# A change to a kernel

A Trainium2 kernel in raw Bass. Each change is traced through the code before it is run; then its result is given, and at the end why.

## The inputs

From the reference program:

~~~python
D_MODEL = 1024
BATCH = 1
SEQ = 128
DEPTH = 1
DEC_BATCH = 1
DEC_SEQ = 512
PAST_LEN = 128
GRID_W = 64
HEAD_DIM = 64
N_HEADS = 12
N_KV_HEADS = 4
GQA_GROUP = N_HEADS // N_KV_HEADS
ATTN_DIM = N_HEADS * HEAD_DIM
KV_DIM = N_KV_HEADS * HEAD_DIM
F_GROUPS = 4
F_HD = 64
F_DIM = F_GROUPS * F_HD
MIX_DIM = F_DIM + ATTN_DIM
IN_DIM = F_DIM + ATTN_DIM + 2 * KV_DIM
WINDOW = 128
Q_BLOCK = 128
ROPE_THETA = 10000.0
N_EXPERTS = 64
TOP_K = 8
N_EXPERT_GROUPS = 8
TOPK_GROUPS = 4
EXPERT_DIM = 256
SHARED_DIM = 256
ROUTED_SCALE = 2.5
MOE_BLOCK = 128
EPS = 1e-6
kernel_name = 'hybrid_fourier_swa_moe_diffusion_step'
_drawn_inputs = setup_inputs
def setup_inputs(seed: int = 0) -> dict:
    key = jax.random.key(seed)
    ks = jax.random.split(key, 24)
    f32 = jnp.float32
    def nrm(k, shape, scale):
        return jax.random.normal(k, shape, f32) * scale
    D = D_MODEL
    return {
        'x_prompt': nrm(ks[0], (BATCH, SEQ, D), 1.0),
        'x_sample': nrm(ks[1], (DEC_BATCH, DEC_SEQ, D), 1.0),
        'cache_k': nrm(ks[2], (DEC_BATCH, DEPTH, PAST_LEN, N_KV_HEADS, HEAD_DIM), 1.0),
        'cache_v': nrm(ks[3], (DEC_BATCH, DEPTH, PAST_LEN, N_KV_HEADS, HEAD_DIM), 1.0),
        'c': nrm(ks[4], (DEC_BATCH, D), 1.0),
        'c_ctx': nrm(ks[5], (D,), 1.0),
        'w_mod': nrm(ks[6], (DEPTH, D, 6 * D), 0.5 * D ** -0.5),
        'b_mod': nrm(ks[7], (DEPTH, 6 * D), 0.02),
        'norm1': 1.0 + nrm(ks[8], (DEPTH, D), 0.05),
        'w_in': nrm(ks[9], (DEPTH, D, IN_DIM), D ** -0.5),
        'w_fourier': nrm(ks[10], (DEPTH, F_GROUPS, F_HD, F_HD), F_HD ** -0.5),
        'sink': nrm(ks[11], (DEPTH, N_HEADS), 0.5),
        'w_out': nrm(ks[12], (DEPTH, MIX_DIM, D), MIX_DIM ** -0.5),
        'norm2': 1.0 + nrm(ks[13], (DEPTH, D), 0.05),
        'w_router': nrm(ks[14], (DEPTH, D, N_EXPERTS), D ** -0.5),
        'router_bias': nrm(ks[15], (DEPTH, N_EXPERTS), 0.01),
        'w_gate': nrm(ks[16], (DEPTH, N_EXPERTS, D, EXPERT_DIM), D ** -0.5),
        'w_up': nrm(ks[17], (DEPTH, N_EXPERTS, D, EXPERT_DIM), D ** -0.5),
        'w_down': nrm(ks[18], (DEPTH, N_EXPERTS, EXPERT_DIM, D), EXPERT_DIM ** -0.5),
        'ws_gate': nrm(ks[19], (DEPTH, D, SHARED_DIM), D ** -0.5),
        'ws_up': nrm(ks[20], (DEPTH, D, SHARED_DIM), D ** -0.5),
        'ws_down': nrm(ks[21], (DEPTH, SHARED_DIM, D), SHARED_DIM ** -0.5),
        'norm_f': 1.0 + nrm(ks[22], (D,), 0.05),
    }
def setup_inputs(seed=0):
    import zlib
    import numpy as np
    out = dict(_drawn_inputs(seed))
    spreads = {}
    factors = {'sink': 8.0}
    for name, (base, spread) in spreads.items():
        noise = np.random.default_rng([zlib.crc32(name.encode()), seed]).standard_normal(out[name].shape)
        drawn = base * np.exp(spread * noise) if base else spread * noise
        out[name] = __import__('jax').numpy.asarray(drawn.astype(out[name].dtype))
    for name, factor in factors.items():
        out[name] = (out[name] * factor).astype(out[name].dtype)
    return out
~~~

## The kernel

This version passes the check below. Parts that the changes do not touch are left out, as marked.

~~~python
from contextlib import ExitStack
import numpy as np
import concourse.bass as bass
from concourse import mybir
F32 = mybir.dt.float32
BF16 = mybir.dt.bfloat16
I32 = mybir.dt.int32
U32 = mybir.dt.uint32
ALU = mybir.AluOpType
ACT = mybir.ActivationFunctionType
AX = mybir.AxisListType.X
P = 128
D = 1024
KD = D // P
LAT = 4
T = 1 + LAT
NTOK = T * P
HD = 64
NH = 12
NKV = 4
FD = 256
PROJ = 1536
E = 64
TOPK = 8
F = 256
EPS = 1e-6
SCALE = HD ** -0.5
NEG = -1e30
ROUTED = 2.5
R = 32
FIXED = 3
UNITS = (4,) * FIXED + (5,) * 6 + (4,) * 15 + (3,) * 22 + (2,) * 18
ORDER = tuple(range(FIXED)) + tuple(FIXED + (i // 2 if i % 2 == 0 else E - FIXED - 1 - i // 2) for i in range(E - FIXED))
FIRST = tuple(sum(UNITS[r] for r in ORDER[:n]) for n in range(E))
TILES = tuple((n, u) for n, r in enumerate(ORDER) for u in range(UNITS[r]))
NQ = len(TILES) // 4
LAST = tuple((FIRST[n] + UNITS[r] - 1) // 4 for n, r in enumerate(ORDER))
XGROUPS = 14
XBLK = 4 * XGROUPS
NT = NQ + XBLK
SLOTS = 5
NROW = NTOK * TOPK
SLOT = 6144
LATER = 2 * KD
C_ID, C_ONE, C_IOTA, C_VT, C_KEY, C_PERM, C_COL, C_N = 0, 128, 256, 384, 392, 456, 520, 524
# ... lines 46 to 89 left out
def build(nc, x_prompt, x_sample, cache_k, cache_v, c, c_ctx, w_mod, b_mod, norm1, w_in, w_fourier, sink,
# ... lines 91 to 93 left out
    with ctx:
        def sb(name, shape, dt=F32):
            return ctx.enter_context(nc.sbuf_tensor(name, shape, dt))
        def sem(name):
            return ctx.enter_context(nc.semaphore(name))
        h2_dram = nc.dram_tensor("h2_rows", (NTOK, D), F32, kind="Internal").ap()
        y_dram = nc.dram_tensor("expert_rows", (NROW, D), F32, kind="Internal").ap()
        mod_dram = nc.dram_tensor("mod_rows", (6, 2, D), F32, kind="Internal").ap()
        ring = sb("ring", [P, 4 * SLOT])
        xs = sb("xs", [P, T, D])
        reg_h = sb("reg_h", [P, 5120])
        reg_p = sb("reg_p", [P, 7680])
        reg_b = sb("reg_b", [P, 6144])
        reg_y = sb("reg_y", [P, 2560])
        def view(reg, off, *dims):
            n = int(np.prod(dims))
            v = reg[:, off:off + n]
            if len(dims) == 2:
                v = v.rearrange("p (a b) -> p a b", a=dims[0])
            if len(dims) == 3:
                v = v.rearrange("p (a b c) -> p a b c", a=dims[0], b=dims[1])
            return v
        def slot(s):
            return s * SLOT
        def keys_of(t):
            if t == 0:
                return [5], 1
            if t == LAT:
                return [4, 2, 3], 3
            return list(range(max(0, t - 2), t + 1)) + [4], 1 if t == 1 else 0
# ... lines 124 to 130 left out
        mix_t = view(reg_h, 0, KD, NTOK)
        u_sb = view(reg_p, 0, T, FD)
        v_sb = view(reg_p, 1280, T + 1, FD)
        q_t = view(reg_p, 2816, T, 6, P)
        k_t = view(reg_b, 0, 2, 6 * P)
        y_cs = [view(reg_b, 1536, 2, 512), view(ring, s3 + 2048, 2, 512)]
# ... lines 137 to 149 left out
        nfbc = view(reg_b, 2048, D)
        h2t = view(reg_p, 0, KD, NTOK)
        eq_ke = view(reg_p, 5120, TOPK, E)
        a_oh = [view(reg_p, 5632, TOPK, P), view(reg_b, 5120, TOPK, P)]
        eq_tmp = view(reg_p, 6656, TOPK, E)
        x2_tmp = view(reg_p, 5632, D)
        up_early, up_late = view(reg_h, 0, 2, F), view(reg_b, 3072, 2, F)
        sh_out = view(reg_h, 2048, 2, D)
# ... lines 158 to 165 left out
        def shared_rows(t):
            return sh_out[:, 1 if t == T - 1 else t % 2, :]
# ... lines 168 to 174 left out
        b_rows = reg_b[0:12, 5376:5888]
        n1_rows = reg_p[0:KD, 7168:7296]
        n1col = sb("n1col", [P, KD])
        sh1 = sb("sh1", [P, KD, 2])
        a1 = sb("a1", [P, KD, 2])
        mod_rows = [view(reg_p, 6656, 512), view(reg_p, 7168, 512), view(reg_b, 5376, 512)]
        pieces = [view(ring, slot(2), 2048), view(ring, slot(2) + 2048, 2048), view(ring, slot(2) + 4096, 2048),
                  view(ring, s3 + 2048, 2048), view(ring, s3 + 4096, 2048), view(reg_b, 0, 2048), view(reg_b, 2048, 2048),
                  view(reg_p, 2816, 2048)]
        nsink = sb("nsink", [P, NH])
        psink = sb("psink", [P, NH])
        sink_in = sb("sink_in", [P, NH])
        ssq = sb("ssq", [P, 3 * T])
        rstd = sb("rstd", [P, 3 * T])
        negm = sb("negm", [P, 2, 6])
        rsum = sb("rsum", [P, 2, 6])
        den = sb("den", [P, 2, 6])
        wr = view(reg_y, 2048, KD, E)
        rbias = sb("rbias", [P, E])
        sig = view(reg_p, 7168, T, E)
        sc = view(reg_p, 7584, E)
        g8 = view(reg_p, 7488, 8, 8)
        gsc = sb("gsc", [P, 8])
        top = sb("top", [P, 8])
        topi = sb("topi", [P, 8], U32)
        gif = sb("gif", [P, 8])
        geq = view(reg_p, 7552, 8, 4)
        gpen = sb("gpen", [P, 8])
        eif = sb("eif", [P, T, TOPK])
# ... lines 204 to 213 left out
        row_f = view(reg_b, 5064, T, TOPK)
        eps = sb("eps", [P, 1])
        tripf = reg_b[0:1, 4896:4896 + XGROUPS]
        tripn = sb("tripn", [1, 1])
# ... lines 218 to 220 left out
        key_row, key_col = view(reg_b, 3584, E), expert_cols[:, 0:1]
        count = view(reg_b, 3648, E)
        beats = sb("beats", [E, E], BF16)
        by_rank = view(reg_b, 3712, 3, E)
# ... lines 225 to 228 left out
        row_i = sb("row_i", [P, NT], U32)
        tok_i = sb("tok_i", [P, NT], U32)
        gate_s = view(reg_p, 7168, NT)
        tokc = sb("tokc", [P, 2], U32)
        rowc = sb("rowc", [P, 2], U32)
        bank = [ctx.enter_context(nc.psum_tensor(f"bank{i}", [P, 512], F32)) for i in range(8)]
        s_c = sem("conditions_in")
        s_small = sem("small_inputs_in")
        s_x = sem("tokens_in")
        s_late = sem("attention_inputs_in")
        s_wf = sem("fourier_weights_in")
        s_late2 = sem("router_inputs_in")
        s_ring = [sem(f"ring_slot{i}_in") for i in range(4)]
        s_ac = sem("act_chain")
        s_dv = sem("dve_chain")
        s_cexp = sem("c_exp")
        s_silu = sem("silu_c_ready")
        s_piece = [sem(f"mod_piece_in{i}") for i in range(8)]
        s_win = [sem(f"projection_weights_in{i}") for i in range(4)]
# ... lines 248 to 257 left out
        s_g2 = sem("g2_rows_in")
        s_ssq = sem("square_sums")
        s_std = sem("std")
        s_xh = sem("xhat_ready")
        s_tr = sem("xhat_transposed")
# ... lines 263 to 360 left out
        def later_piece(i):
            return pieces[i % 4], s_piece[i % 4], 16 * (i // 4 + 2)
        def arrived(eng, what, n):
            eng.wait_ge(s_ring[where[what, n]], 16 * nth[what, n])
        SHARED = 2
        homes = (view(ring, slot(3), SLOT), view(ring, slot(0), SLOT), view(ring, slot(1), SLOT), view(ring, slot(2), SLOT),
                 view(reg_p, 0, SLOT))
        def gate_up_in(n):
            return s_gu[n % SLOTS], 32 * (n // SLOTS + 1)
        def down_in(n):
            return s_dn[n % SLOTS], 16 * (n // SLOTS + 1)
        def at_least(eng, s, value):
            if not isinstance(value, int) or value > 0:
                eng.wait_ge(s, value)
        def w_gu(home):
            return home[:, 0:4096].rearrange("p (w k f) -> p k w f", w=2, k=KD)
        def w_dn(home):
            return home[:, 4096:SLOT].rearrange("p (k n) -> p k n", k=2)
# ... lines 379 to 386 left out
        @block.sync
        def _(sp):
            sp.dma_start(cv[:, 0, :], c_ctx.rearrange("(p k) -> p k", p=P)).then_inc(s_c, 16)
            sp.dma_start(cv[:, 1, :], c[0].rearrange("(p k) -> p k", p=P)).then_inc(s_c, 16)
            for k in range(KD):
                sp.dma_start(pieces[k], wmod_v[:, k, 0:2048]).then_inc(s_piece[k], 16)
            for n in range(4):
                sp.dma_start(view(ring, slot(n // 2) + 2 * PROJ * (n % 2), 2, PROJ), win_v[:, 2 * n:2 * n + 2, :])\
                  .then_inc(s_win[n], 16)
            sp.dma_start(early, early_c).then_inc(s_late, 16)
            sp.dma_start(sink_in[:], sink.to_broadcast([P, NH])).then_inc(s_late, 16)
            sp.dma_start(kctx, cache_k[0, 0].rearrange("s h d -> s (h d)")).then_inc(s_late, 16)
            sp.dma_start(v_sb[:, T, :], cache_v[0, 0].rearrange("s h d -> s (h d)")).then_inc(s_late, 16)
            sp.dma_start(wr[:], w_router[0].rearrange("(p k) e -> p k e", p=P)).then_inc(s_late2, 16)
            sp.dma_start(rbias[:], router_bias.to_broadcast([P, E])).then_inc(s_late2, 16)
            for i in range(LATER):
                sp.wait_ge(s_mpe, i + 1 if i < 4 else KD + i - 3)
                buf, s, _ = later_piece(i)
                sp.dma_start(buf, wmod_v[:, i % KD, 2048 * (1 + i // KD):2048 * (2 + i // KD)]).then_inc(s, 16)
            def mod_rows_out(q):
                sp.wait_ge(s_mrow, q + 1)
                for j in range(4):
                    sp.dma_start(mod_dram[2 * q + j // 2, :, 512 * (j % 2):512 * (j % 2) + 512],
                                 mod_rows[q][R * j:R * j + 2, :]).then_inc(s_mout, 16)
# ... lines 411 to 424 left out
            def broadcast(to, row, s):
                sp.dma_start(to, row.to_broadcast([P, D])).then_inc(s, 16)
# ... lines 427 to 434 left out
            def rows_of(w, e):
                return w[e] if isinstance(e, int) else w[bass.ds(e, 1)].rearrange("e p n -> (e p) n")
            def load_gate_up(n, e):
                home, s = homes[n % SLOTS], s_gu[n % SLOTS]
                sp.dma_start(home[:, 0:2048], rows_of(wg_v, e)).then_inc(s, 16)
                sp.dma_start(home[:, 2048:4096], rows_of(wu_v, e)).then_inc(s, 16)
            def load_down(n, e):
                sp.dma_start(homes[n % SLOTS][:, 4096:SLOT], rows_of(wd_v, e)).then_inc(s_dn[n % SLOTS], 16)
# ... lines 443 to 483 left out
            def token_rows(n):
                return ring[:, (n % 6) * 4096:(n % 6 + 1) * 4096].rearrange("p (k d) -> p k d", k=4)
# ... lines 486 to 495 left out
            for t in range(T):
                sp.wait_ge(s_fin, t + 1)
                dst = y_prompt[0] if t == 0 else y_sample[0, (t - 1) * P:t * P, :]
                sp.dma_start(dst, xs[:, t, :]).then_inc(s_out, 16)
            sp.wait_ge(s_out, 16 * T)
            sp.wait_ge(s_nk, 32)
        @block.gpsimd
        def _(pool):
            def shared_add(pool, t):
                pool.wait_ge(s_sho, t + 1)
                out = shared_rows(t)
                pool.tensor_tensor(out, out, g2bc[:, min(t, 1), :], ALU.mult).then_inc(s_shm, 1)
                pool.wait_ge(s_shm, t + 1)
                pool.tensor_tensor(xs[:, t, :], xs[:, t, :], out, ALU.add).then_inc(s_shx, 1)
            pool.memset(silu_w, 0.0).then_inc(s_clr, 1)
            pool.memset(eps[:], EPS).then_inc(s_clr, 1)
            pool.memset(w_bd, 0.0).then_inc(s_clr, 1)
            pool.wait_ge(s_clr, 3)
# ... lines 514 to 522 left out
            for t in range(T):
                pool.wait_ge(s_x2, 2 * t + 2)
                pool.tensor_tensor(xs[:, t, :], xs[:, t, :], x2_tmp, ALU.add).then_inc(s_x2r, 1)
                pool.wait_ge(s_h2a, t + 1)
                pool.tensor_tensor(h2row[:, t % 2, :], h2row[:, t % 2, :], sh2bc[:, min(t, 1), :], ALU.add)\
                    .then_inc(s_h2, 1)
            def shared_h(pool, t):
                pool.wait_ge(s_shs, t + 1)
                if t >= 2:
                    pool.wait_ge(s_sht, t - 1)
                up = (up_early if t < 2 else up_late)[:, t % 2, :]
                pool.tensor_tensor(hh[:, t % 2, :], sg[:, t % 2, :], up, ALU.mult).then_inc(s_shh, 1)
# ... lines 535 to 550 left out
            def gather(p):
                pool.indirect_dma_start(out=xg[:, p, :], out_offset=None, in_=h2_dram,
                                        in_offset=bass.IndirectOffsetOnAxis(ap=tokc[:, p:p + 1], axis=0),
                                        bounds_check=NTOK - 1, oob_is_err=False).then_inc(s_xg[p], 16)
            def scatter(cb, p, copied, earlier):
                at_least(pool, s_yo[p], earlier)
                pool.sem_inc(s_pool, 1)
                pool.tensor_copy(rowc[:, p:p + 1], row_i[:, bass.ds(cb, 1)]).then_inc(s_idx, 1)
                pool.wait_ge(s_ya, cb + 1)
                pool.wait_ge(s_yb, cb + 1)
                pool.wait_ge(s_idx, copied)
                pool.sem_inc(s_pool, 1)
                pool.indirect_dma_start(out=y_dram, out_offset=bass.IndirectOffsetOnAxis(ap=rowc[:, p:p + 1], axis=0),
                                        in_=yb[:, p, :], in_offset=None,
                                        bounds_check=NROW - 1, oob_is_err=False).then_inc(s_yo[p], 16)
            COPIES = 2 * NQ
            def copies_before(b):
                return 2 + min(b, NQ - 2) + max(b - 1, 0)
# ... lines 569 to 599 left out
        def _(act):
            n_chain = [0]
            def link(ins):
                n_chain[0] += 1
                ins.then_inc(s_ac, 1)
                act.wait_ge(s_ac, n_chain[0])
            act.dma_start(keep[:], keep_c).then_inc(s_small, 16)
            act.dma_start(b_rows, b_mod[0].rearrange("(n c) -> n c", c=512)).then_inc(s_small, 16)
            act.dma_start(n1_rows, norm1[0].rearrange("(k p) -> k p", k=KD)).then_inc(s_small, 16)
            act.dma_start(xs[:, 0, :], x_prompt[0]).then_inc(s_x, 16)
            act.dma_start(xs[:, 1:T, :], x_sample[0].rearrange("(t p) d -> p t d", p=P)).then_inc(s_x, 16)
            act.wait_ge(s_c, 32)
            act.activation(cw[:], cv[:], ACT.Exp, scale=-1.0).then_inc(s_cexp, 1)
            act.wait_ge(s_x, 32)
            for t in range(T):
                last = act.activation(view(reg_p, 4864, D), xs[:, t, :], ACT.Square,
                                      accum_out=ssq[:, t:t + 1])
                if t < T - 1:
                    link(last)
            last.then_inc(s_ssq, 1)
            act.wait_ge(s_ssq, 1)
            act.wait_ge(s_clr, 2)
            act.activation(rstd[:, 0:T], ssq[:, 0:T], ACT.Sqrt, scale=1.0 / D, bias=eps[:]).then_inc(s_std, 1)
            def h1_half(t):
                act.wait_ge(s_tr, 2 * t + 1)
                if t == 0:
                    act.wait_ge(s_a1, 2)
                for k in range(4):
                    cond = min(t, 1)
                    last = act.activation(h1t[:, k, t * P:(t + 1) * P], bank[2][:, k * P:(k + 1) * P], ACT.Identity,
                                          scale=a1[:, k, cond:cond + 1], bias=sh1[:, k, cond:cond + 1])
                last.then_inc(s_h1a, 1)
            def q_out(t):
                act.wait_ge(s_qk, 2 * t + 1)
                act.copy(q_t[:, t, 0:4, :].rearrange("p a b -> p (a b)"), bank[6][:, :]).then_inc(s_qa, 1)
            h1_half(0)
            for t in range(T):
                if t + 1 < T:
                    h1_half(t + 1)
                act.wait_ge(s_pa, 2 * t + 1)
                if t >= 2:
                    act.wait_ge(s_rot, t - 2) if t > 2 else act.wait_ge(s_qk, 2)
                act.copy(qk[:, t % 2, 0:384], bank[4][:, 0:384]).then_inc(s_ea, 1)
                act.wait_ge(s_pa, 2 * t + 2)
                act.copy(u_sb[:, t, :], bank[4 if t else 6][:, 0:FD]).then_inc(s_ea, 1)
                if t >= 1:
# ... lines 646 to 652 left out
            def fourier_y(n):
                act.wait_ge(s_fy, n + 1)
                if n >= 2:
                    act.wait_ge(s_fm, n - 1)
                wn = (P, 512)[n % 2]
                act.copy(y_cs[n % 2][:, 0, 0:wn], bank[3 * (n % 2)][:, 0:wn])
                act.copy(y_cs[n % 2][:, 1, 0:wn], bank[3 * (n % 2) + 1][:, 0:wn]).then_inc(s_fa, 1)
            def fourier_out(n):
                act.wait_ge(s_fm, n + 1)
                w0, wn = ((0, P), (P, 512))[n % 2]
                act.copy(mix_t[:, n // 2, w0:w0 + wn], bank[2][:, 0:wn]).then_inc(s_fo, 1)
# ... lines 664 to 672 left out
            PAIRS = 6 * T
            def exps(p):
                n, g = divmod(p, 3)
                nk = P * len(keys_of(turn[n // 2])[0])
                if g == 0 and n >= 2:
                    act.wait_ge(s_den, n - 1)
                for b in range(2):
                    act.wait_ge(s_nm, 2 * p + b + 1)
                    c = 2 * g + b
                    act.activation(prob[:, p % 3, b, 0:nk], prob[:, p % 3, b, 0:nk], ACT.Exp, scale=-1.0,
                                   bias=negm[:, n % 2, c:c + 1], accum_out=rsum[:, n % 2, c:c + 1]).then_inc(s_ex, 1)
            def probs_out(p):
                n, g = divmod(p, 3)
                nt = len(keys_of(turn[n // 2])[0])
                act.wait_ge(s_pt, 2 * p + 2)
                if n:
                    act.wait_ge(s_pvu, n)
                act.copy(prob_t[1][:, 0:nt, g * P:(g + 1) * P],
                         bank[5][:, 0:nt * P].rearrange("p (m q) -> p m q", m=nt)).then_inc(s_pta, 1)
            def sink_exp(n):
                act.wait_ge(s_se, n + 1)
                act.activation(den[:, n % 2, :], den[:, n % 2, :], ACT.Exp).then_inc(s_sx, 1)
            def recip_out(n):
                act.wait_ge(s_rr, n + 1)
                if n:
                    act.wait_ge(s_mta, n)
                act.copy(recip_t.rearrange("p a b -> p (a b)"), bank[7][:, 0:3 * P]).then_inc(s_rs, 1)
# ... lines 700 to 705 left out
                if p + 2 < PAIRS:
                    exps(p + 2)
                if p % 3 == 0:
                    sink_exp(p // 3)
            recip_out(2 * T - 1)
            def norm2_of(t):
                act.wait_ge(s_x2r, t + 1)
                act.activation(h2row[:, t % 2, :], xs[:, t, :], ACT.Square,
                               accum_out=ssq[:, T + t:T + t + 1]).then_inc(s_ssq, 1)
                act.wait_ge(s_ssq, 1 + t + 1)
                act.activation(rstd[:, T + t:T + t + 1], ssq[:, T + t:T + t + 1], ACT.Sqrt, scale=1.0 / D,
                               bias=eps[:]).then_inc(s_std, 1)
            def logit_exp(t):
                act.wait_ge(s_r, t + 1)
                act.activation(sig[:, t, :], bank[6 + t % 2][:, 0:E], ACT.Exp, scale=-1.0).then_inc(s_re, 1)
            def shared_silu(t):
                act.wait_ge(s_shg, t + 1)
                if t >= 2:
                    act.wait_ge(s_shh, t - 1)
                if t == 2:
                    act.wait_ge(s_h2, T)
                act.copy((up_early if t < 2 else up_late)[:, t % 2, :], bank[2 + t % 2][:, F:2 * F])
                act.activation(sg[:, t % 2, :], bank[2 + t % 2][:, 0:F], ACT.Silu).then_inc(s_shs, 1)
# ... lines 729 to 743 left out
            def shared_out(t):
                act.wait_ge(s_shd, t + 1)
                if t >= 2:
                    act.wait_ge(s_shx, t if t == T - 1 else t - 1)
                act.copy(shared_rows(t)[:, 0:512], bank[0][:, :])
                act.copy(shared_rows(t)[:, 512:1024], bank[1][:, :]).then_inc(s_sho, 1)
            def shared_rest(t):
                act.wait_ge(s_sht, t + 1)
                act.copy(h_t[:, t % 2, :], bank[4][:, 0:2 * P]).then_inc(s_she, 1)
                shared_out(t)
# ... lines 754 to 761 left out
            def xt_half(b, p):
                act.wait_ge(s_xt, b + 1)
                act.copy(xg_t[:, p, 0:512], bank[0][:, :]).then_inc(s_xa, 1)
            def h_t_out(cb, p):
                act.wait_ge(s_ht, cb + 1)
                act.copy(h_t[:, p, :], bank[4][:, 0:2 * P]).then_inc(s_he, 1)
            def y_half(cb, p, scattered):
                act.wait_ge(s_y, cb + 1)
                at_least(act, s_yo[p], scattered)
                act.activation(yb[:, p, 0:512], bank[5][:, :], ACT.Copy, scale=gate_s[:, bass.ds(cb, 1)]).then_inc(s_ya, 1)
            act.wait_ge(s_tab, 1)
            act.wait_ge(s_shx, T - 1)
            xt_half(0, 0)
            def silu(b, p):
                act.wait_ge(s_g, b + 1)
                at_least(act, s_h, b - 1)
                act.activation(sg[:, p, :], bank[2 + p][:, 0:F], ACT.Silu).then_inc(s_sg, 1)
# ... lines 779 to 796 left out
                        b = i * 4 + NQ + j
                        xt_half(b, 0)
                        silu(b, 0)
                        h_t_out(b, 0)
                        y_half(b, 0, i * 64 + 16 * (n_even + j))
            for t in range(T):
                act.wait_ge(s_x3, t + 1)
                act.activation(yb[:, 1, :], xs[:, t, :], ACT.Square,
                               accum_out=ssq[:, 2 * T + t:2 * T + t + 1]).then_inc(s_ssq, 1)
                act.wait_ge(s_ssq, 1 + T + t + 1)
                act.activation(rstd[:, 2 * T + t:2 * T + t + 1], ssq[:, 2 * T + t:2 * T + t + 1], ACT.Sqrt,
                               scale=1.0 / D, bias=eps[:]).then_inc(s_std, 1)
        @block.vector
        def _(dve):
            n_chain = [0]
            def link(ins):
                n_chain[0] += 1
                ins.then_inc(s_dv, 1)
                dve.wait_ge(s_dv, n_chain[0])
            dve.wait_ge(s_cexp, 1)
            link(dve.tensor_scalar_add(cw[:], cw[:], 1.0))
            link(dve.reciprocal(cw[:], cw[:]))
            dve.wait_ge(s_clr, 1)
            dve.tensor_tensor(silu_w[:, :, 0:2], cv[:].rearrange("p c k -> p k c"), cw[:].rearrange("p c k -> p k c"), ALU.mult)\
               .then_inc(s_silu, 1)
            dve.wait_ge(s_small, 48)
            dve.tensor_copy(onesb[:], ones)
            dve.wait_ge(s_n1t, 1)
            dve.tensor_copy(n1col[:], bank[1][:, 0:KD]).then_inc(s_n1, 1)
            def rows(q):
                dve.wait_ge(s_mpe, KD * (q + 1))
                dve.tensor_copy(mod_rows[q], bank[(0, 0, 1)[q]][:, :]).then_inc(s_mrow, 1)
            dve.wait_ge(s_std, 1)
            link(dve.reciprocal(rstd[:, 0:T], rstd[:, 0:T]))
            def xhat(t):
                if t >= 2:
                    dve.wait_ge(s_tr, 2 * (t - 1))
                dve.tensor_scalar(xh[:, t % 2, :], xs[:, t, :], rstd[:, t:t + 1], None, ALU.mult).then_inc(s_xh, 1)
            xhat(0)
            xhat(1)
            rows(0)
            dve.wait_ge(s_mrt, 1)
            dve.wait_ge(s_n1, 1)
            cols = bank[1][:, :].rearrange("p (k j x) -> p k j x", k=4, j=4)
            for hf in range(2):
                ks = slice(4 * hf, 4 * hf + 4)
                dve.scalar_tensor_tensor(a1[:, ks, :], cols[:, :, 2 + hf, 0:2], 1.0,
                                         n1col[:, ks].unsqueeze(2).to_broadcast([P, 4, 2]), ALU.add, ALU.mult)
                dve.tensor_copy(sh1[:, ks, :], cols[:, :, hf, 0:2]).then_inc(s_a1, 1)
            def h1_half(t):
                dve.wait_ge(s_tr, 2 * t + 2)
                if t == 0:
                    dve.wait_ge(s_a1, 2)
                for k in range(4, 8):
                    cond = min(t, 1)
                    last = dve.tensor_scalar(h1t[:, k, t * P:(t + 1) * P], bank[3][:, (k - 4) * P:(k - 3) * P],
                                             a1[:, k, cond:cond + 1], sh1[:, k, cond:cond + 1], ALU.mult, ALU.add)
                last.then_inc(s_h1b, 1)
            def qk_out(t):
                dve.wait_ge(s_qk, 2 * t + 2)
                kt = 5 if t == 0 else t - 1
                dve.tensor_copy(q_t[:, t, 4:6, :].rearrange("p a b -> p (a b)"), bank[7][:, 0:256])
                dve.tensor_copy(k_t[:, :, kt * P:(kt + 1) * P],
                                bank[7][:, 256:512].rearrange("p (a b) -> p a b", a=2)).then_inc(s_qb, 1)
            h1_half(0)
            xhat(2)
            for t in range(T):
                if t + 1 < T:
                    h1_half(t + 1)
                if t + 3 < T:
                    xhat(t + 3)
                dve.wait_ge(s_pb, 2 * t + 1)
                if t == 2:
                    dve.wait_ge(s_qk, 2)
                    dve.wait_ge(s_nk, 32)
# ... lines 872 to 915 left out
            PAIRS = 6 * T
# ... lines 917 to 929 left out
            def sink_logits(n):
                if n >= 2:
                    dve.wait_ge(s_rr, n - 1)
                dve.wait_ge(s_nm, 6 * n + 6)
                dve.tensor_tensor(den[:, n % 2, :], negm[:, n % 2, :], psink[:, 6 * (n % 2):6 * (n % 2) + 6], ALU.add).then_inc(s_se, 1)
            def probs_out(p):
                n, g = divmod(p, 3)
                nt = len(keys_of(turn[n // 2])[0])
                dve.wait_ge(s_pt, 2 * p + 1)
                if n:
                    dve.wait_ge(s_pvu, n)
                dve.tensor_copy(prob_t[0][:, 0:nt, g * P:(g + 1) * P],
                                bank[4][:, 0:nt * P].rearrange("p (m q) -> p m q", m=nt)).then_inc(s_ptb, 1)
            def denominators(n):
                dve.wait_ge(s_sx, n + 1)
                dve.wait_ge(s_ex, 6 * n + 6)
                link(dve.tensor_tensor(den[:, n % 2, :], den[:, n % 2, :], rsum[:, n % 2, :], ALU.add))
                dve.reciprocal(den[:, n % 2, :], den[:, n % 2, :]).then_inc(s_den, 1)
            def mix_out(n):
                i, a = divmod(n, 2)
                t = turn[i]
                dve.wait_ge(s_pvu, n + 1)
                dve.wait_ge(s_rs, n + 1)
                dve.tensor_tensor(mix_t[:, 2 + 3 * a:5 + 3 * a, t * P:(t + 1) * P],
                                  bank[6][:, 0:3 * P].rearrange("p (g q) -> p g q", g=3), recip_t, ALU.mult).then_inc(s_mta, 1)
# ... lines 955 to 968 left out
            def h2t_half(t):
                dve.wait_ge(s_t2, 2 * t + 2)
                dve.tensor_copy(h2t[:, 4:8, t * P:(t + 1) * P], bank[5][:, :].rearrange("p (a b) -> p a b", a=4))\
                   .then_inc(s_t2b, 1)
            def route(t):
                sg_t = sig[:, t, :]
                dve.wait_ge(s_re, t + 1)
                link(dve.tensor_scalar_add(sg_t, sg_t, 1.0))
                link(dve.reciprocal(sg_t, sg_t))
                link(dve.tensor_tensor(sc[:], sg_t, rbias[:], ALU.add))
                for g in range(8):
# ... lines 980 to 1000 left out
                link(dve.tensor_reduce(gsum[:, 0:1], gate[:, t, :], AX, ALU.add))
                link(dve.reciprocal(gsum[:, 1:2], gsum[:, 0:1]))
                dve.tensor_scalar(gate[:, t, :], gate[:, t, :], gsum[:, 1:2], ROUTED, ALU.mult, ALU.mult).then_inc(s_gm, 1)
            dve.wait_ge(s_bc, 7 * 16)
            dve.wait_ge(s_a2, 4)
            dve.wait_ge(s_late2, 32)
            for t in range(T):
                cond = min(t, 1)
                for hf in range(2):
                    dve.wait_ge(s_op, 2 * t + hf + 1)
                    if t:
                        dve.wait_ge(s_x2r, t)
                    cols = slice(512 * hf, 512 * hf + 512)
                    dve.tensor_tensor(x2_tmp[:, cols], bank[2 * (t % 2) + hf][:, :], g1bc[:, cond, cols], ALU.mult)\
                       .then_inc(s_x2, 1)
                if t:
                    h2t_half(t - 1)
                r = slice(T + t, T + t + 1)
                dve.wait_ge(s_std, 1 + t + 1)
                link(dve.reciprocal(rstd[:, r], rstd[:, r]))
                dve.scalar_tensor_tensor(h2row[:, t % 2, :], xs[:, t, :], rstd[:, r], a2bc[:, cond, :],
                                         ALU.mult, ALU.mult).then_inc(s_h2a, 1)
                if t == T - 1:
                    h2t_half(t)
                    dve.wait_ge(s_x2r, T)
                    route(T - 3)
                if t and t != T - 2:
                    route(t - 1)
# ... lines 1029 to 1037 left out
            with nc.allow_low_precision("zeros and ones are exact"):
                dve.tensor_scalar(beats[:], key_row[0:E], key_col[0:E], None, ALU.is_lt).then_inc(s_beat, 1)
            dve.tensor_copy(count, cnt)
            dve.wait_ge(s_rank, 1)
            rank = bank[5][0:E, 0:E]
# ... lines 1043 to 1049 left out
            dve.tensor_tensor(late, pos, rooms.unsqueeze(1).to_broadcast([P, T, E]), ALU.is_ge)
            link(dve.tensor_tensor(over, count, rooms, ALU.subtract))
            link(dve.tensor_scalar(xb[:], over, 0.0, None, ALU.is_gt))
            for m in range(1, T):
# ... lines 1054 to 1103 left out
            def xt_half(b, p):
                dve.wait_ge(s_xt, b + 1)
                dve.tensor_copy(xg_t[:, p, 512:1024], bank[1][:, :]).then_inc(s_xb, 1)
            def y_half(cb, p, scattered):
                dve.wait_ge(s_y, cb + 1)
                at_least(dve, s_yo[p], scattered)
                dve.tensor_scalar(yb[:, p, 512:1024], bank[6][:, :], gate_s[:, bass.ds(cb, 1)], None, ALU.mult)\
                   .then_inc(s_yb, 1)
            xt_half(0, 0)
            def gated(b, p):
                dve.wait_ge(s_sg, b + 1)
                at_least(dve, s_ht, b - 1)
                dve.tensor_tensor(hh[:, p, :], sg[:, p, :], bank[2 + p][:, F:2 * F], ALU.mult).then_inc(s_h, 1)
# ... lines 1117 to 1131 left out
                        b = i * 4 + NQ + j
                        xt_half(b, 0)
                        gated(b, 0)
                        y_half(b, 0, i * 64 + 16 * (n_even + j))
            dve.wait_ge(s_nf, 16)
            dve.wait_ge(s_g2, 32)
            dve.wait_ge(s_shx, T)
            def finished(t):
                r = slice(2 * T + t, 2 * T + t + 1)
                dve.wait_ge(s_std, 1 + T + t + 1)
                link(dve.reciprocal(rstd[:, r], rstd[:, r]))
                dve.scalar_tensor_tensor(xs[:, t, :], xs[:, t, :], rstd[:, r], nfbc, ALU.mult, ALU.mult).then_inc(s_fin, 1)
            def first_rows(t):
                n = 2 * t
                rows = ring[:, (n % 6) * 4096:(n % 6 + 1) * 4096]
                dve.wait_ge(s_row[n % 6], 16 * (n // 6 + 1))
                link(dve.tensor_tensor(rows[:, 0:2048], rows[:, 0:2048], rows[:, 2048:4096], ALU.add))
                link(dve.tensor_tensor(rows[:, 0:1024], rows[:, 0:1024], rows[:, 1024:2048], ALU.add))
                return rows[:, 0:1024]
            def joined(t, half):
                dve.wait_ge(s_tp, t + 1)
                for hf in range(2):
                    cols = slice(512 * hf, 512 * hf + 512)
                    last = dve.tensor_tensor(half[:, cols], half[:, cols], bank[2 * (t % 2) + hf][:, :], ALU.add)
                last.then_inc(s_tq, 1)
                dve.wait_ge(s_tq, t + 1)
                dve.tensor_tensor(yb[:, 0, :], half, g2bc[:, min(t, 1), :], ALU.mult).then_inc(s_fr, 1)
                dve.wait_ge(s_fr, t + 1)
                dve.tensor_tensor(xs[:, t, :], xs[:, t, :], yb[:, 0, :], ALU.add).then_inc(s_x3, 1)
            half = first_rows(0)
            for t in range(T - 1):
                ahead = first_rows(t + 1)
                if t == T - 2:
                    link(dve.tensor_tensor(ahead, ahead, g2bc[:, 1, :], ALU.mult))
                    link(dve.tensor_tensor(xs[:, T - 1, :], xs[:, T - 1, :], ahead, ALU.add))
                joined(t, half)
                if t:
# ... lines 1169 to 1173 left out
            for hf in range(2):
                cols = slice(512 * hf, 512 * hf + 512)
                link(dve.tensor_tensor(yb[:, 0, cols], bank[2 * (t % 2) + hf][:, :], g2bc[:, 1, cols], ALU.mult))
                last = dve.tensor_tensor(xs[:, t, cols], xs[:, t, cols], yb[:, 0, cols], ALU.add)
            last.then_inc(s_x3, 1)
            finished(T - 1)
        @block.tensor
        def _(pe):
            def xhat_t(t):
                pe.wait_ge(s_xh, t + 1)
                v = xh[:, t % 2, :].rearrange("p (k q) -> p k q", k=KD)
                for hf in range(2):
                    if t:
                        pe.wait_ge((s_h1a, s_h1b)[hf], t)
                    for k in range(4):
                        last = pe.transpose(bank[2 + hf][:, k * P:(k + 1) * P], v[:, 4 * hf + k, :], ident)
                    last.then_inc(s_tr, 1)
            WIDTHS = (384, 384, FD, 2 * FD)
            def win_part(k, g):
                w = view(ring, slot(k // 4), 4, PROJ)[:, k % 4, :]
                if g < 2:
                    return w[:, FD + 384 * g:FD + 384 * (g + 1)].rearrange("p (b g d) -> p g b d", b=2, g=3)
                return w[:, 0:FD] if g == 2 else w[:, FD + NH * HD:PROJ]
            def first_projection():
                pe.wait_ge(s_h1a, 1)
                pe.wait_ge(s_h1b, 1)
                for k in range(KD):
                    if k % 2 == 0:
                        pe.wait_ge(s_win[k // 2], 16)
                    for g in range(4):
                        last = pe.matmul(bank[4 + g][:, 0:WIDTHS[g]], h1t[:, k, 0:P], win_part(k, g),
                                         start=(k == 0), stop=(k == KD - 1))
                        if k == KD - 1:
                            last.then_inc((s_pa, s_pb)[g % 2], 1)
            def projection(t, groups):
                pe.wait_ge(s_h1a, t + 1)
                pe.wait_ge(s_h1b, t + 1)
                for g in groups:
                    pe.wait_ge((s_ea, s_eb)[g % 2], 2 * t + g // 2)
                    for k in range(KD):
                        last = pe.matmul(bank[4 + g % 2][:, 0:WIDTHS[g]], h1t[:, k, t * P:(t + 1) * P], win_part(k, g),
                                         start=(k == 0), stop=(k == KD - 1))
                    last.then_inc((s_pa, s_pb)[g % 2], 1)
# ... lines 1217 to 1230 left out
            def mod_bias(q):
                for j in range(4):
                    pe.matmul(bank[(0, 0, 1)[q]][R * j:R * j + R, :], ident[0:12, 4 * q + j:4 * q + j + 1].to_broadcast([12, R]),
                              b_rows, start=True, stop=False)
            def mod_piece(q, k, buf):
                for j in range(4):
                    last = pe.matmul(bank[(0, 0, 1)[q]][R * j:R * j + R, :], silu_w[:, k, :], buf[:, 512 * j:512 * j + 512],
                                     start=False, stop=(k == KD - 1))
                last.then_inc(s_mpe, 1)
            def later_pieces(n):
                for i in range(2 * n, 2 * n + 2):
                    q, k = 1 + i // KD, i % KD
                    if k == 0:
                        if q == 1:
                            pe.wait_ge(s_mrow, 1)
                        else:
                            pe.wait_ge(s_a1, 2)
                        mod_bias(q)
                    buf, s, v = later_piece(i)
                    pe.wait_ge(s, v)
                    mod_piece(q, k, buf)
# ... lines 1252 to 1255 left out
            for k in range(KD):
                pe.wait_ge(s_piece[k], 16)
                mod_piece(0, k, pieces[k])
            xhat_t(0)
            pe.wait_ge(s_n1, 1)
            pe.wait_ge(s_mrow, 1)
            for k in range(4):
                last = pe.transpose(bank[1][:, k * P:(k + 1) * P], mod_rows[0][:, k * P:(k + 1) * P], ident)
            last.then_inc(s_mrt, 1)
            for t in range(T):
                if t + 1 < T:
                    xhat_t(t + 1)
                if t == 0:
                    first_projection()
                else:
                    projection(t, (0, 1))
                    later_pieces(2 * t - 1)
                    projection(t, (2, 3))
                    qk_t(t - 1)
                if t < T - 1:
                    later_pieces(2 * t)
            pe.wait_ge(s_mrow, 3)
            pe.wait_ge(s_wf, 64)
            pe.wait_ge(s_late, 64)
            for x, o in ((0, D_C64), (1, D_S64)):
# ... lines 1281 to 1303 left out
            def fourier_map(n):
                wn = (P, 512)[n % 2]
                pe.wait_ge(s_fa, n + 1)
                if n:
                    pe.wait_ge(s_fo, n)
                for x in range(2):
                    last = pe.matmul(bank[2][:, 0:wn], m_cs[:, x, n // 2, :], y_cs[n % 2][:, x, 0:wn], start=(x == 0), stop=(x == 1))
                last.then_inc(s_fm, 1)
# ... lines 1312 to 1325 left out
            PAIRS = 6 * T
            def scores(p):
# ... lines 1328 to 1333 left out
                else:
                    pe.wait_ge(s_fa, 4)
                    pe.wait_ge(s_fo, 4)
                first = 0
                while first < len(keys):
                    end = first + 1
                    while end < len(keys) and keys[end] == keys[end - 1] + 1:
                        end += 1
                    for b in range(2):
                        half = slice(64 * b, 64 * b + 64)
                        last = pe.matmul(bank[2 * (p % 2) + b][:, first * P:end * P], q_t[half, t, 3 * a + g, :],
                                         k_t[half, a, keys[first] * P:(keys[end - 1] + 1) * P], start=True, stop=True)
                        if end == len(keys):
                            last.then_inc(s_s, 1)
                    first = end
            def probs_t(p):
                nt = len(keys_of(turn[p // 6])[0])
                for b in range(2):
                    pe.wait_ge(s_ex, 2 * p + b + 1)
                    if p:
                        pe.wait_ge((s_ptb, s_pta)[b], p)
                    for m in range(nt):
                        last = pe.transpose(bank[4 + b][:, m * P:(m + 1) * P], prob[:, p % 3, b, m * P:(m + 1) * P], ident)
                    last.then_inc(s_pt, 1)
# ... lines 1358 to 1389 left out
            def out_projection(t, hf):
                if t >= 2:
                    pe.wait_ge(s_x2, 2 * (t - 2) + hf + 1)
                for k in range(KD):
                    w = view(ring, slot(where["wout", k // 4]), 4, D)[:, k % 4, 512 * hf:512 * hf + 512]
                    last = pe.matmul(bank[2 * (t % 2) + hf][:, :], mix_t[:, k, t * P:(t + 1) * P], w,
                                     start=(k == 0), stop=(k == KD - 1))
                last.then_inc(s_op, 1)
            def h2_t(t):
                pe.wait_ge(s_h2, t + 1)
                if t:
                    pe.wait_ge(s_t2a, t)
                    pe.wait_ge(s_t2b, t)
                v = h2row[:, t % 2, :].rearrange("p (q k) -> p k q", k=KD)
                for k in range(KD):
                    last = pe.transpose(bank[4 + k // 4][:, (k % 4) * P:(k % 4 + 1) * P], v[:, k, :], ident)
                    if k % 4 == 3:
                        last.then_inc(s_t2, 1)
            def router(t):
                pe.wait_ge(s_t2a, t + 1)
                pe.wait_ge(s_t2b, t + 1)
                if t >= 2:
                    pe.wait_ge(s_re, t - 1)
                for k in range(KD):
                    last = pe.matmul(bank[6 + t % 2][:, 0:E], h2t[:, k, t * P:(t + 1) * P], wr[:, k, :],
                                     start=(k == 0), stop=(k == KD - 1))
                last.then_inc(s_r, 1)
# ... lines 1417 to 1428 left out
            def gate_up(home, out, x_of):
                w = w_gu(home)
                for k in range(KD):
                    last = pe.matmul(bank[out][:, :], x_of(k), w[:, k], start=(k == 0), stop=(k == KD - 1))
                return last
            def h_transposes(src):
                v = src.rearrange("p (q j) -> p j q", j=2)
                for j in range(2):
                    last = pe.transpose(bank[4][:, j * P:(j + 1) * P], v[:, j, :], ident)
                return last
            def down(home, outs, src):
                w = w_dn(home)
                for hf in range(2):
                    for j in range(2):
                        last = pe.matmul(bank[outs[hf]][:, :], src[:, j * P:(j + 1) * P], w[:, j, 512 * hf:512 * hf + 512],
                                         start=(j == 0), stop=(j == 1))
                return last
            def shared_down(t):
                pe.wait_ge(s_shh, t + 1)
                if t:
                    pe.wait_ge(s_she, t)
                h_transposes(hh[:, t % 2, :]).then_inc(s_sht, 1)
                pe.wait_ge(s_she, t + 1)
                if t:
                    pe.wait_ge(s_sho, t)
                down(shared, (0, 1), h_t[:, t % 2, :]).then_inc(s_shd, 1)
            def shared_up(t):
                if t >= 2:
                    pe.wait_ge(s_shs, t - 1)
                gate_up(shared, 2 + t % 2, lambda k: h2t[:, k, t * P:(t + 1) * P]).then_inc(s_shg, 1)
# ... lines 1459 to 1502 left out
            def block_transposes(b, p, gathered):
                pe.wait_ge(s_xg[p], gathered)
                v = xg[:, p, :].rearrange("p (q k) -> p k q", k=KD)
                for k in range(KD):
                    last = pe.transpose(bank[k // 4][:, (k % 4) * P:(k % 4 + 1) * P], v[:, k, :], ident)
                last.then_inc(s_xt, 1)
            def block_h(cb, p):
                pe.wait_ge(s_h, cb + 1)
                at_least(pe, s_he, cb)
                h_transposes(hh[:, p, :]).then_inc(s_ht, 1)
# ... lines 1513 to 1585 left out
_INS = ["x_prompt", "x_sample", "cache_k", "cache_v", "c", "c_ctx", "w_mod", "b_mod", "norm1", "w_in", "w_fourier",
        "sink", "w_out", "norm2", "w_router", "router_bias", "w_gate", "w_up", "w_down", "ws_gate", "ws_up",
        "ws_down", "norm_f"]
_OUTS = [("y_prompt", (1, P, D)), ("y_sample", (1, LAT * P, D)), ("new_k", (1, 1, P, NKV, HD)),
         ("new_v", (1, 1, P, NKV, HD))]
def kernel(**inputs):
# ... lines 1592 to 1597 left out
    for name, a in given:
        arrays[f"in_{name}"] = a
        args.append(nc.dram_tensor(f"in_{name}", a.shape, mybir.dt.from_np(a.dtype), kind="ExternalInput").ap())
    for name, shape in _OUTS:
        args.append(nc.dram_tensor(f"out_{name}", shape, F32, kind="ExternalOutput").ap())
# ... lines 1603 to 1606 left out
~~~

## The check

Each version is built for the chip and then run in the instruction-level simulator with its race detector on. The run must end, and the outputs must be finite and agree with the reference within bounds. A version can fail by a data race, a semaphore race, a deadlock, NaN or inf, wrong values, a read of memory that it has not written, or a refusal by the build. The simulator fills memory that was never written with NaN and refuses most reads of bytes that still belong to an earlier tile.

## Change 1, to the kernel above

~~~diff
--- before.py
+++ after.py
@@ -393,6 +393,8 @@
             for n in range(4):
                 sp.dma_start(view(ring, slot(n // 2) + 2 * PROJ * (n % 2), 2, PROJ), win_v[:, 2 * n:2 * n + 2, :])\
                   .then_inc(s_win[n], 16)
+                if n == 1:
+                    sp.dma_start(xs[:, 1:T, :], x_sample[0].rearrange("(t p) d -> p t d", p=P)).then_inc(s_x, 16)
             sp.dma_start(early, early_c).then_inc(s_late, 16)
             sp.dma_start(sink_in[:], sink.to_broadcast([P, NH])).then_inc(s_late, 16)
             sp.dma_start(kctx, cache_k[0, 0].rearrange("s h d -> s (h d)")).then_inc(s_late, 16)
@@ -607,19 +609,19 @@
             act.dma_start(b_rows, b_mod[0].rearrange("(n c) -> n c", c=512)).then_inc(s_small, 16)
             act.dma_start(n1_rows, norm1[0].rearrange("(k p) -> k p", k=KD)).then_inc(s_small, 16)
             act.dma_start(xs[:, 0, :], x_prompt[0]).then_inc(s_x, 16)
-            act.dma_start(xs[:, 1:T, :], x_sample[0].rearrange("(t p) d -> p t d", p=P)).then_inc(s_x, 16)
             act.wait_ge(s_c, 32)
             act.activation(cw[:], cv[:], ACT.Exp, scale=-1.0).then_inc(s_cexp, 1)
-            act.wait_ge(s_x, 32)
-            for t in range(T):
-                last = act.activation(view(reg_p, 4864, D), xs[:, t, :], ACT.Square,
-                                      accum_out=ssq[:, t:t + 1])
-                if t < T - 1:
-                    link(last)
-            last.then_inc(s_ssq, 1)
-            act.wait_ge(s_ssq, 1)
+            def squares(first, end, count):
+                for t in range(first, end):
+                    last = act.activation(view(reg_p, 4864, D), xs[:, t, :], ACT.Square, accum_out=ssq[:, t:t + 1])
+                    if t < end - 1:
+                        link(last)
+                last.then_inc(s_ssq, 1)
+                act.wait_ge(s_ssq, count)
+                act.activation(rstd[:, first:end], ssq[:, first:end], ACT.Sqrt, scale=1.0 / D, bias=eps[:]).then_inc(s_std, 1)
             act.wait_ge(s_clr, 2)
-            act.activation(rstd[:, 0:T], ssq[:, 0:T], ACT.Sqrt, scale=1.0 / D, bias=eps[:]).then_inc(s_std, 1)
+            act.wait_ge(s_x, 16)
+            squares(0, 1, 1)
             def h1_half(t):
                 act.wait_ge(s_tr, 2 * t + 1)
                 if t == 0:
@@ -633,6 +635,8 @@
                 act.wait_ge(s_qk, 2 * t + 1)
                 act.copy(q_t[:, t, 0:4, :].rearrange("p a b -> p (a b)"), bank[6][:, :]).then_inc(s_qa, 1)
             h1_half(0)
+            act.wait_ge(s_x, 32)
+            squares(1, T, 2)
             for t in range(T):
                 if t + 1 < T:
                     h1_half(t + 1)
@@ -712,7 +716,7 @@
                 act.wait_ge(s_x2r, t + 1)
                 act.activation(h2row[:, t % 2, :], xs[:, t, :], ACT.Square,
                                accum_out=ssq[:, T + t:T + t + 1]).then_inc(s_ssq, 1)
-                act.wait_ge(s_ssq, 1 + t + 1)
+                act.wait_ge(s_ssq, 2 + t + 1)
                 act.activation(rstd[:, T + t:T + t + 1], ssq[:, T + t:T + t + 1], ACT.Sqrt, scale=1.0 / D,
                                bias=eps[:]).then_inc(s_std, 1)
             def logit_exp(t):
@@ -803,7 +807,7 @@
                 act.wait_ge(s_x3, t + 1)
                 act.activation(yb[:, 1, :], xs[:, t, :], ACT.Square,
                                accum_out=ssq[:, 2 * T + t:2 * T + t + 1]).then_inc(s_ssq, 1)
-                act.wait_ge(s_ssq, 1 + T + t + 1)
+                act.wait_ge(s_ssq, 2 + T + t + 1)
                 act.activation(rstd[:, 2 * T + t:2 * T + t + 1], ssq[:, 2 * T + t:2 * T + t + 1], ACT.Sqrt,
                                scale=1.0 / D, bias=eps[:]).then_inc(s_std, 1)
         @block.vector
@@ -827,13 +831,12 @@
                 dve.wait_ge(s_mpe, KD * (q + 1))
                 dve.tensor_copy(mod_rows[q], bank[(0, 0, 1)[q]][:, :]).then_inc(s_mrow, 1)
             dve.wait_ge(s_std, 1)
-            link(dve.reciprocal(rstd[:, 0:T], rstd[:, 0:T]))
+            link(dve.reciprocal(rstd[:, 0:1], rstd[:, 0:1]))
             def xhat(t):
                 if t >= 2:
                     dve.wait_ge(s_tr, 2 * (t - 1))
                 dve.tensor_scalar(xh[:, t % 2, :], xs[:, t, :], rstd[:, t:t + 1], None, ALU.mult).then_inc(s_xh, 1)
             xhat(0)
-            xhat(1)
             rows(0)
             dve.wait_ge(s_mrt, 1)
             dve.wait_ge(s_n1, 1)
@@ -859,6 +862,9 @@
                 dve.tensor_copy(k_t[:, :, kt * P:(kt + 1) * P],
                                 bank[7][:, 256:512].rearrange("p (a b) -> p a b", a=2)).then_inc(s_qb, 1)
             h1_half(0)
+            dve.wait_ge(s_std, 2)
+            link(dve.reciprocal(rstd[:, 1:T], rstd[:, 1:T]))
+            xhat(1)
             xhat(2)
             for t in range(T):
                 if t + 1 < T:
@@ -1016,7 +1022,7 @@
                 if t:
                     h2t_half(t - 1)
                 r = slice(T + t, T + t + 1)
-                dve.wait_ge(s_std, 1 + t + 1)
+                dve.wait_ge(s_std, 2 + t + 1)
                 link(dve.reciprocal(rstd[:, r], rstd[:, r]))
                 dve.scalar_tensor_tensor(h2row[:, t % 2, :], xs[:, t, :], rstd[:, r], a2bc[:, cond, :],
                                          ALU.mult, ALU.mult).then_inc(s_h2a, 1)
@@ -1138,7 +1144,7 @@
             dve.wait_ge(s_shx, T)
             def finished(t):
                 r = slice(2 * T + t, 2 * T + t + 1)
-                dve.wait_ge(s_std, 1 + T + t + 1)
+                dve.wait_ge(s_std, 2 + T + t + 1)
                 link(dve.reciprocal(rstd[:, r], rstd[:, r]))
                 dve.scalar_tensor_tensor(xs[:, t, :], xs[:, t, :], rstd[:, r], nfbc, ALU.mult, ALU.mult).then_inc(s_fin, 1)
             def first_rows(t):
@@ -1198,6 +1204,8 @@
                 pe.wait_ge(s_h1a, 1)
                 pe.wait_ge(s_h1b, 1)
                 for k in range(KD):
+                    if k == KD - 2:
+                        xhat_t(1)
                     if k % 2 == 0:
                         pe.wait_ge(s_win[k // 2], 16)
                     for g in range(4):
@@ -1263,11 +1271,11 @@
                 last = pe.transpose(bank[1][:, k * P:(k + 1) * P], mod_rows[0][:, k * P:(k + 1) * P], ident)
             last.then_inc(s_mrt, 1)
             for t in range(T):
-                if t + 1 < T:
-                    xhat_t(t + 1)
                 if t == 0:
                     first_projection()
                 else:
+                    if t + 1 < T:
+                        xhat_t(t + 1)
                     projection(t, (0, 1))
                     later_pieces(2 * t - 1)
                     projection(t, (2, 3))
~~~

### Trace

1. Hunks in order.
 - SP: the `xs[:, 1:T, :]` load is issued after `s_win` part 1 and increments `s_x` by 16.
 - ACT head: the same load is removed there. `squares(first, end, count)` replaces the loop, with waits `s_x` 16 and later 32. It touches `ssq`, `rstd`, scratch `reg_p[4864:5888]`, `s_ssq` and `s_std`.
 - ACT after `h1_half(0)`: `squares(1, T, 2)`.
 - ACT `norm2_of` and the final loop: `s_ssq` targets rise by one.
 - DVE: the reciprocal is split into column 0 and columns 1 to 4, and `xhat(1)` moves after `h1_half(0)`. `s_std` targets rise by one.
 - PE: `xhat_t(1)` moves inside `first_projection` at k = 6, on banks 2 and 3. `xhat_t(t + 1)` for t ≥ 1 stays before `projection`.

2. Semaphore `s_x`. There are two incrementers. ACT issues `act.dma_start(xs[:, 0, :], x_prompt[0]).then_inc(s_x, 16)`. SP issues `sp.dma_start(xs[:, 1:T, :], ...).then_inc(s_x, 16)`. Before the change the only printed wait was `act.wait_ge(s_x, 32)`, which needs both DMAs in full. The total is 32, so any mixture ends in the same state.

3. The new first wait is `act.wait_ge(s_x, 16)`, and the next ACT instruction reads `xs[:, 0, :]`. Can the sample load supply those 16? The question is whether SP's DMA is held until ACT has passed its wait. SP's stream up to that point is two `s_c` loads, eight `s_piece` loads, `s_win` parts 0 and 1, then the sample load. There is no `wait_ge` among these lines; SP's first is `sp.wait_ge(s_mpe, ...)` in the later-piece loop. Nothing holds it.

4. Does issue order help? ACT issues the prompt load fourth on its queue and SP issues the sample load thirteenth on its own, so the prompt load is likely to land first. That is not an order. The Trainium skill's DMA page says the SDMA engines finish independently and each contributes its own increment, and that with two DMAs in flight on one semaphore a wait for the first's full count can pass on increments of the second. Here, for example, 10 increments from the prompt load and 6 from the sample load make 16 while six engines' shares of `xs[:, 0, :]` are still in flight. Both DMAs span 128 partitions, so each gives up to 16 separate increments. The wait at 16 can therefore be met by different increments, and the following Square has no other line tying it to the prompt load.

5. Could an earlier ACT wait close it? `act.wait_ge(s_c, 32)` covers the two conditioning loads. `act.wait_ge(s_clr, 2)` covers Pool memsets. Neither concerns the `xs` writes. The suspicion stands: the wait is ambiguous, and the read of `xs[:, 0, :]` is unordered with its write as a consequence.

6. `ssq` and `rstd` counts. `squares(0, 1, 1)`: one Square, no link, `s_ssq` = 1, Sqrt on column 0, `s_std` = 1. `squares(1, 5, 2)`: t = 1, 2, 3 linked, t = 4 gives `s_ssq` = 2, Sqrt gives `s_std` = 2. `norm2_of(0)` makes `s_ssq` 3 and waits 2 + 0 + 1 = 3; `norm2_of(4)` waits 7. The final loop waits 2 + 5 + 0 + 1 = 8 up to 12. The DVE targets match: 3 to 7, then 8 to 12. These counts agree.

7. Order of reciprocals. DVE waits `s_std` 1, inverts column 0 and links. After `h1_half(0)` it waits `s_std` 2, inverts `rstd[:, 1:T]` and links before `xhat(1)`. Disjoint columns, and Sqrt of columns 1 to 4 precedes `s_std` = 2. `xhat(1)` also reads `xs[:, 1, :]`, which ACT saw at `s_x` 32 before raising `s_std` to 2; at 32 every increment is in, so that half is sound.

8. Deadlock trial. PE `xhat_t(0)` needs `s_xh` 1, given by `xhat(0)`, and raises `s_tr` to 2. ACT `h1_half(0)` waits `s_tr` 1 and `s_a1` 2; DVE reaches `s_a1` through `rows(0)` and `s_mrt`, before which PE needs only `s_xh` 1 and the pieces. PE then enters `first_projection`, whose `s_h1a` and `s_h1b` 1 come from both halves. At k = 6, `xhat_t(1)` waits `s_xh` 2, which needs `s_std` 2 from ACT after its `h1_half(0)`, with no PE dependency beyond `s_tr`. DVE `xhat(2)` waits `s_tr` 2, already met. Then `h1_half(1)` waits `s_tr` 3 and 4, given at k = 6. In the loop `xhat(3)` waits `s_tr` 4. For t = 1, `xhat_t(2)` needs `s_xh` 3, given; for t = 3, `xhat_t(4)` needs `xhat(4)`, issued in DVE's t = 1 trip after `s_tr` 6. No cycle on the printed lines.

9. PSUM at the moved transposes. `xhat_t(1)` writes banks 2 and 3 while open groups lie in banks 4 to 7, so the groups' has-written state is untouched by it. ACT and DVE have finished reading banks 2 and 3 by `s_h1a` and `s_h1b` ≥ 1, which `xhat_t(1)` waits for.

10. Scratch moved later. `reg_p[4864:5888]` overlaps `q_t`, which covers 2816 to 6656, at t = 2 and 3. `pieces[7]` ends at 4864, and `mod_rows[0]` starts at 6656. ACT's `q_out` writes come after ACT's own wait for `s_ssq` 2, which covers these Squares. DVE's q writes for those t need `s_qk`, which is raised only after projections needing `s_h1a`, incremented by ACT after this Square. `qk_t` is partly left out, but the printed chain passes through `projection(t)`.

11. Forecast. The one certain fault is the wait at 16 on `s_x`, shared by two unordered DMAs from two queues. It occurs at the wait itself, before the Square of `xs[:, 0, :]` that could be counted as a data race, and it does not depend on which load lands first. The rest of the change closes. A semaphore race is expected to be reported first; the data race on `xs[:, 0, :]` is its consequence.

Verdict before the run: it fails with a semaphore race (chance of passing: 4 in 100).

### Result

The version failed with a semaphore race.

~~~text
SemaphoreRace: Activation (I-2473) waits for semaphore $102 tokens_in >= 16, which can be met by Activation (I-2468) (incremented it to 16) and also by SP (I-64) (incremented it to 32): on hardware the wait may pass after either.
~~~

## Trying a fix

Steps 3 and 4 found this fault. The waiter I-2473 is `act.wait_ge(s_x, 16)`; I-2468 is ACT's prompt load and I-64 is SP's sample load, both on $102 `tokens_in`. One cure is a semaphore for each load, so the sample load and its wait receive one.

~~~diff
--- before.py
+++ after.py
@@ -236,4 +236,5 @@
         s_small = sem("small_inputs_in")
         s_x = sem("tokens_in")
+        s_sample = sem("sample_tokens_in")
         s_late = sem("attention_inputs_in")
         s_wf = sem("fourier_weights_in")
@@ -395,5 +396,5 @@
                   .then_inc(s_win[n], 16)
                 if n == 1:
-                    sp.dma_start(xs[:, 1:T, :], x_sample[0].rearrange("(t p) d -> p t d", p=P)).then_inc(s_x, 16)
+                    sp.dma_start(xs[:, 1:T, :], x_sample[0].rearrange("(t p) d -> p t d", p=P)).then_inc(s_sample, 16)
             sp.dma_start(early, early_c).then_inc(s_late, 16)
             sp.dma_start(sink_in[:], sink.to_broadcast([P, NH])).then_inc(s_late, 16)
@@ -636,5 +637,5 @@
                 act.copy(q_t[:, t, 0:4, :].rearrange("p a b -> p (a b)"), bank[6][:, :]).then_inc(s_qa, 1)
             h1_half(0)
-            act.wait_ge(s_x, 32)
+            act.wait_ge(s_sample, 16)
             squares(1, T, 2)
             for t in range(T):
~~~

With one DMA on each semaphore, 16 on `s_x` means the whole prompt tile and 16 on `s_sample` the four sample tiles, so both Squares follow their data. A left-out wait for 32 on `s_x` would now deadlock, and a left-out user of the `reg_p` scratch could race with the later Squares. Neither appears in the printed lines, and the other counts agree, so passing is likely. Chance of passing: 85 in 100.

The patched version passed the check.

The pass confirms that the semaphore shared by the two loads under the wait for 16 was the fault. One semaphore per load cures it, though it is not the only cure: the sample load could stay on `s_x` if it were ordered after ACT's wait for 16. The patch keeps the sample load on SP, the split Squares and the moved transposes. The patched version was not run on a chip. The forecast guessed at left-out lines: a left-out wait for 32 on `s_x` or a left-out user of the `reg_p` scratch. The pass shows neither a deadlock nor a race from them.

## Why change 1 failed

The rule that decides the case is in the message, and the Trainium skill's DMA page supports it: a DMA's engines post their increments separately, so two DMAs in flight on one semaphore can fill a count together. In the passing kernel both loads also shared `s_x`, but the only printed wait was for 32, the full total.

A chip could be harmed: Square may read `xs[:, 0, :]` before it has all landed, giving a wrong `ssq` (not run).

The trace in hindsight. The forecast was right. Steps 3 and 4 decided it.

Step 8 is too narrow where it says that PE needs "only `s_xh` 1 and the pieces": PE also waits for `s_n1` and `s_mrow` before it raises `s_mrt`. DVE raises both before it waits for `s_mrt`. The step's "no PE dependency beyond `s_tr`" is too narrow as well: ACT's `h1_half(0)` also waits for `s_a1`, which needs PE's `s_mrt`. PE raises `s_mrt` before `first_projection`, so the step's conclusion stands.

Step 10 rested partly on the left-out `qk_t`. The failing run leaves steps 6 to 10 untested, though the patched version, which keeps that code, passed.

To carry over. When a change adds a wait for part of a semaphore's total, check every increment that the wait does not mean to count, whether it comes from the same queue or another. Where the wait counts a DMA's increments, it must be ordered after the wait or after the increments that the wait counts; where it is ordered after neither, add such an order, wait for the full total or give the load its own semaphore.
